# A change to a kernel

A Trainium2 kernel in raw Bass. Each change is traced through the code before it is run; then its result is given, and at the end why.

## The inputs

From the reference program:

~~~python
D_MODEL = 2048
BATCH = 1
SEQ = 512
DEPTH = 1
D_MIX = D_MODEL
SSM_WIDTH = D_MIX // 2
SSM_GROUP = 16
SSM_GROUPS = SSM_WIDTH // SSM_GROUP
SSM_STATE = 64
SSM_CHUNK = 128
DIFF_WIDTH = D_MIX // 4
DIFF_HEADS = 4
DIFF_HEAD_DIM = DIFF_WIDTH // (2 * DIFF_HEADS)
DIFF_V_DIM = 2 * DIFF_HEAD_DIM
XATTN_WIDTH = D_MIX - SSM_WIDTH - DIFF_WIDTH
XATTN_HEADS = 4
XATTN_HEAD_DIM = XATTN_WIDTH // XATTN_HEADS
MEM_TOKENS = 256
ROPE_THETA = 10000.0
Q_BLOCK = 128
NORM_EPS = 1e-6
MASK_VALUE = -1e30
_first_inputs = first_inputs
_narrow_inputs = first_inputs
CHUNK = 64
MIX_WIDTH = D_MODEL
CONV_WIDTH = MIX_WIDTH // 2
CONV_GROUPS = 16
CONV_K = 3
GLA_WIDTH = MIX_WIDTH - CONV_WIDTH
GLA_HEADS = 4
GLA_DK = GLA_WIDTH // 2
GLA_HEAD_K = GLA_DK // GLA_HEADS
GLA_HEAD_V = GLA_WIDTH // GLA_HEADS
GLA_RANK = 16
GLA_TAU = 16.0
EPS = 1e-6
SPLIT_SIZES = (CONV_WIDTH, CONV_WIDTH, CONV_WIDTH, CONV_WIDTH,
               GLA_DK, GLA_DK, GLA_WIDTH, GLA_WIDTH, GLA_RANK)
N_KV = 4
def setup_inputs(seed=0):
    out = dict(first_inputs(seed))
    for name, value in second_inputs(seed + 1).items():
        if name != "x":
            out[name + "_2"] = value
    for name, value in third_inputs(seed + 2).items():
        if name != "x":
            out[name + "_3"] = value
    return out
def setup_inputs(seed=0):
    import zlib
    import numpy as np
    out = dict(_drawn_inputs(seed))
    spreads = {}
    factors = {'norm_g_2': 8.0,
     'conv_b_2': 8.0,
     'gla_w_up_2': 8.0,
     'gla_b_gate_2': 64.0,
     'gla_norm_g_2': 49.886}
    for name, (base, spread) in spreads.items():
        noise = np.random.default_rng([zlib.crc32(name.encode()), seed]).standard_normal(out[name].shape)
        drawn = base * np.exp(spread * noise) if base else spread * noise
        out[name] = __import__('jax').numpy.asarray(drawn.astype(out[name].dtype))
    for name, factor in factors.items():
        out[name] = (out[name] * factor).astype(out[name].dtype)
    return out
~~~

## The kernel

This version passes the check below. Parts that the changes do not touch are left out, as marked.

~~~python
import concourse.bass as bass
from concourse import mybir
from contextlib import ExitStack
import math
F32 = mybir.dt.float32
F32R = mybir.dt.float32r
I32 = mybir.dt.int32
ALU = mybir.AluOpType
ACT = mybir.ActivationFunctionType
AX = mybir.AxisListType
P = 128
SEQ = 512
# ... lines 13 to 15 left out
NC = 512
EPS = 1e-6
NEG = -1e30
RING = 4
SLOT = 1024
# ... lines 21 to 38 left out
        self.full, self.free = full, free
        self.uses, self.freed = [0] * 8, [0] * 8
        self.at, self.turn = {}, {"P": 0, "S": 0, "N": 0}
    def plan(self, stage, key, pool, releases=1):
# ... lines 43 to 49 left out
        before = self.freed[b]
        self.freed[b] += releases
        self.at[stage, key] = (b, self.uses[b], before, self.freed[b])
    def bank(self, stage, key=0):
        return self.at[stage, key][0]
    def take(self, pe, stage, key=0):
        b, _, before, _ = self.at[stage, key]
        if before:
            pe.wait_ge(self.free[b], before)
    def filled(self, stage, key=0):
        b, use, _, _ = self.at[stage, key]
        return self.full[b], use
    def full_sem(self, stage, key=0):
        return self.full[self.at[stage, key][0]]
    def free_sem(self, stage, key=0):
        return self.free[self.at[stage, key][0]]
    def released(self, stage, key=0):
        b, _, _, after = self.at[stage, key]
        return self.free[b], after
    def half_released(self, stage, key=0):
        b, _, _, after = self.at[stage, key]
# ... lines 71 to 78 left out
def deal(script, steps):
    n, tiles, out, done = 0, sum(st[0] == "tile" for st in script), [], 0
    for st in script:
# ... lines 82 to 94 left out
DF_H, DF_D, DF_V = 4, 64, 128
XA_H, XA_D, MEM = 4, 128, 256
# ... lines 97 to 100 left out
def block1(K):
    nc, T, ps, bk = K.nc, K.T, K.ps, K.bk
# ... lines 103 to 113 left out
    mx, sums, rs = K.keep(2, 2), K.keep(4, 2), K.keep(2, 2)
# ... lines 115 to 180 left out
    col, c0 = {}, 0
# ... lines 182 to 186 left out
        st = ("tile", 1, name, i)
        if name == "mk":
            K.tile(st, [(WM, i * P, P)], "T", P, memT, MEM)
# ... lines 190 to 192 left out
            K.tile(st, [(WG, i * P, P)], "T", P, ych_hi, SEQ, kt=8, lo=ych_lo)
        else:
            K.tile(st, [(W, col[name] + i * P, P)], "T", P, h_hi, SEQ, lo=h_lo)
        return st
    script = [("x_rstd", 0), ("x_turn", 0), ("x_rstd", 1), ("x_turn", 1), ("x_parts", 0), ("x_rstd", 2), ("x_turn", 2),
              ("x_rstd", 3), ("x_turn", 3), ("b1_tables", 0), ("x_parts", 1), ("x_parts", 2), ("x_parts", 3), ("ss_0", 0)]
    ut = [tile("us", i) for i in range(S_C)]
    mt = [t_ for h in range(XA_H) for t_ in (tile("mk", h), tile("mv", h))]
    K.tiles[mt[0]]["after"] += [(("m_turn", tt), k4) for tt in range(2) for k4 in range(KT // 4)]
    gates = [tile("gd", h) for h in range(DF_H)] + [tile("gx", h) for h in range(XA_H)]
# ... lines 203 to 219 left out
    K.mids[qt[0][1]], K.mids[qt[0][2]] = [("rope", 0, 0)], [("rope", 0, 1)]
# ... lines 221 to 226 left out
    at = {u: n for n, u in enumerate(units)}
# ... lines 228 to 246 left out
        K.mids[tq] = [("vturn", h)] + attention_steps(n)
        script += [tq] + attention_steps(n + 1)
        K.mids[tk] = [("rope", h + 1, 0), p2.pop(0)]
        script += [tk] + attention_steps(n + 2)
        K.mids[tv] = [("rope", h + 1, 1), p2.pop(0)]
        script += [tv] + attention_steps(n + 3)
        n += 4
    K.mids[xt[0]] = [("vturn", DF_H - 1)] + attention_steps(n)
    script += [xt[0], p2.pop(0)] + attention_steps(n + 1)
    K.mids[xt[1]] = attention_steps(n + 2)
# ... lines 257 to 261 left out
        K.mids[t_] = attention_steps(n) if n < len(units) + 3 else []
# ... lines 263 to 269 left out
    K.mids[gs[7]] = K.mids[gs[7]] + [("ych_parts", 0)]
    K.wo_order[1] = [4, 5, 6, 7, 0, 1, 2, 3]
# ... lines 272 to 277 left out
    for st in script + [m for ms in K.mids.values() for m in ms]:
# ... lines 279 to 301 left out
    K.s_mem = s_mem
# ... lines 303 to 324 left out
        for tt in range(MEM // P):
# ... lines 326 to 343 left out
        K.par_count[1] = n
# ... lines 345 to 433 left out
    def turn_rows(pe, st, rows, scale):
        for k4 in range(KT // 4):
            bk.take(pe, st, k4)
            for j in range(4):
                kk = 4 * k4 + j
# ... lines 439 to 442 left out
        tt = st[1]
# ... lines 444 to 446 left out
        tt = st[1]
        pe.wait_ge(s_diag, TT + tt + 1)
        turn_rows(pe, st, mem_rows[:, tt, :], diag[:, tt, :])
    def first_tile_waits(pe, kk):
        if kk % 4 == 0:
            for tt in range(TT):
                pe.wait_ge(*bk.released(("x_turn", tt), kk // 4))
# ... lines 454 to 522 left out
        nc.tensor.matmul(ps(st), lhsT=perm[:, :], rhs=raw[:, j, :], start=True, stop=True).then_inc(bk.full_sem(st), 1)
# ... lines 524 to 526 left out
        for tt in range(TT):
# ... lines 528 to 578 left out
        for tt in range(TT):
# ... lines 580 to 632 left out
        tt = st[1]
        r1 = K.rstd[:, tt:tt + 1]
        if tt in x_square:
# ... lines 636 to 640 left out
        tt = st[1]
# ... lines 642 to 647 left out
    def act_x_parts(act, L, st):
        tt = st[1]
# ... lines 650 to 652 left out
        for k4 in range(KT // 4):
            act.wait_ge(*bk.filled(src, k4))
            for j in range(4):
                kk = 4 * k4 + j
# ... lines 657 to 676 left out
        L(nc.scalar.activation(pc_re, pc_re, ACT.Copy, scale=sgn[:, 1:2]))
        L(nc.scalar.activation(pc_im, pc_im, ACT.Copy, scale=-1.0))
        L.settle()
        act.sem_inc(s_pow, 1)
    def act_vturn(act, L, st):
# ... lines 682 to 685 left out
        nc.scalar.activation(v[:, h % 2, :, :], ps(st).rearrange("p (t c) -> p t c", c=P), ACT.Copy).then_inc(bk.free_sem(st), 1)
# ... lines 687 to 690 left out
    def act_sp_b(act, L, st):
        c = st[1]
        for j in range(2):
# ... lines 694 to 696 left out
            nc.scalar.activation(inm[:, 4 * j:4 * j + 4, :].rearrange("p g m -> p (g m)"), ps(st, ("i", j)),
                                 ACT.Copy).then_inc(bk.free_sem(st, ("i", j)), 1)
        for j in range(2):
# ... lines 700 to 704 left out
            nc.scalar.activation(krow[0:S_H, 4 * j:4 * j + 4, :].rearrange("p g m -> p (g m)"), ps(st, ("k", j))[0:S_H, :],
                                 ACT.Copy).then_inc(bk.free_sem(st, ("k", j)), 1)
    def act_sp_c(act, L, st):
        c = st[1]
        act.wait_ge(*bk.filled(st))
        nc.scalar.activation(vst[:, :, :, 4 * c:4 * c + 4].rearrange("p s b q -> p s q b"),
                             ps(st).rearrange("p (s q b) -> p s q b", s=2, b=S_B), ACT.Copy).then_inc(bk.free_sem(st), 1)
    def act_sp_d(act, L, st):
# ... lines 713 to 716 left out
        for r in range(2):
            act.wait_ge(*bk.filled(st, r))
            nc.scalar.activation(pairs_[:, :, r, :], ps(st, r)[:, 0:SEQ // 2].rearrange("p (q b) -> p q b", b=S_B),
                                 ACT.Copy).then_inc(bk.free_sem(st, r), 1)
# ... lines 721 to 724 left out
    def act_ych_parts(act, L, st):
        act.wait_ge(*bk.filled(("at_v", len(units) - 1)))
        act.wait_ge(s_gelu, S_C)
        for c in range(S_C):
            nc.scalar.activation(ych_hi[:, c, :], ych[:, c, :], ACT.Copy).then_inc(s_chi, 1)
# ... lines 730 to 745 left out
    def act_at_t(act, L, st):
# ... lines 747 to 752 left out
        nc.scalar.activation(pT[:, u % 2, 0:n], ps(st)[:, 0:n], ACT.Copy).then_inc(bk.free_sem(st), 1)
# ... lines 754 to 764 left out
    K.act_wo_row[1] = act_wo_row
# ... lines 766 to 770 left out
        for part in TWO_PI:
# ... lines 772 to 775 left out
    def vec_scale(vec, L, r1, no, rows=None):
# ... lines 777 to 785 left out
        nc.vector.tensor_scalar(diag[:, no % TT, :], K.ident[:, :], r1, None, ALU.mult).then_inc(s_diag, 1)
    def vec_x_rstd(vec, L, st):
        tt = st[1]
        if tt not in x_square:
# ... lines 790 to 792 left out
        tt = st[1]
        vec.wait_ge(*bk.filled(("x_turn", tt), KT // 4 - 1))
        vec_scale(vec, L, mem_rstd[:, tt:tt + 1], TT + tt)
    def vec_x_parts(vec, L, st):
        tt = st[1]
        src = ("x_turn", tt)
        for k4 in range(KT // 4):
            vec.wait_ge(*bk.half_released(src, k4))
            for j in range(4):
                kk = 4 * k4 + j
# ... lines 803 to 806 left out
        tt = st[1]
# ... lines 808 to 988 left out
    def vec_scan(vec, L, st):
        part = st[1]
# ... lines 991 to 1020 left out
    def vec_ych_parts(vec, L, st):
        for c in range(S_C):
            vec.wait_ge(s_chi, c + 1)
            nc.vector.tensor_tensor(ych_lo[:, c, :], ych[:, c, :], ych_hi[:, c, :], ALU.subtract).then_inc(s_clo, 1)
# ... lines 1025 to 1117 left out
    K.vec_wo_row[1] = vec_wo_row
    def vec_final(vec, L, st):
        tt = st[2]
# ... lines 1121 to 1126 left out
    K.y_base[1] = K.y_count
    K.y_count += KT
    K.mix_parts[1] = (K.A_parts.rearrange("p (k t) -> p k t", t=SEQ), K.B_parts.rearrange("p (k t) -> p k t", t=SEQ))
    K.sq_junk[1], K.wo_releases[1] = junk, 2
    K.wo_src[1] = (T["w_out"][0], yT)
    K.params[1] = pool_params
# ... lines 1133 to 1136 left out
    K.mix_wait[1] = mix_wait
    def glu_waits(pe, kk):
        pe.wait_ge(s_clo, kk + 1)
    K.tiles[ut[0]]["by_k"], K.tiles[glu[0]]["by_k"] = first_tile_waits, glu_waits
# ... lines 1141 to 1161 left out
def block2(K):
    nc, T, ps, bk = K.nc, K.T, K.ps, K.bk
# ... lines 1164 to 1176 left out
    K.norm_parts[2], K.norm_gain_wait[2] = norm_parts, norm_gain_wait
# ... lines 1178 to 1181 left out
    gd = a("b2_gd", NC)
# ... lines 1183 to 1192 left out
    w_up = a("w_up", C2_DK)
# ... lines 1194 to 1203 left out
    K.norm_gain[2] = (norm_g, None)
    col, c0 = {}, 0
    for n, w in (("ch", 1024), ("cb", 1024), ("cc", 1024), ("cz", 1024),
                 ("gq", 512), ("gk", 512), ("gv", 1024), ("gr", 1024), ("gd", 16)):
        col[n] = c0
        c0 += w
    def tile(name, i, mode="T", w=P):
        st = ("tile", 2, name, i)
        K.tile(st, [(T["w_in_2"][0], col[name] + i * w, w)], mode, w, h_hi, SEQ, lo=h_lo)
# ... lines 1213 to 1218 stand in the diff
        heads.append([tile("gk", h), tile("gq", h), tile("gv", h, "N", GLA_VD),
                      tile("gr", 2 * h), tile("gr", 2 * h + 1)])
# ... lines 1221 to 1229 left out
    for st in script:
# ... lines 1231 to 1242 left out
    s_up = K.sem("gate_weights_loaded")
# ... lines 1244 to 1249 left out
    def pool_params(pool):
        n = 0
        with nc.allow_non_contiguous_dma(reason="small per-channel parameters"):
# ... lines 1253 to 1261 left out
        K.par_count[2] = n
    def pool_norm(pool, st):
        _, _, tt = st
        g = K.blocks.index(2)
        if tt == 0:
# ... lines 1267 to 1272 stand in the diff
        else:
            pool.wait_ge(K.x_done, (g - 1) * TT + tt + 1)
# ... lines 1275 to 1279 left out
                pool.dma_start(X[:, tt, :], x_keep[tt * P:(tt + 1) * P, :]).then_inc(s_back, 16)
            pool.dma_start(fg, T["final_g_2"].partition_broadcast(P)).then_inc(s_fg, 16)
    def pe_gate(pe, st):
# ... lines 1283 to 1291 stand in the diff
        pe.wait_ge(s_kd, h + 1)
        bk.take(pe, st, "t")
        for tt in range(TT):
            mm = nc.tensor.transpose(ps(st, "t")[:, tt * P:(tt + 1) * P], kd[:, tt * P:(tt + 1) * P], K.ident[:, :])
        mm.then_inc(bk.full_sem(st, "t"), 1)
    def pe_u(pe, st):
# ... lines 1298 to 1301 left out
        for half in range(2):
            for par in range(2):
                bk.take(pe, st, (half, par))
                for j in range(2):
                    tt = 2 * half + j
                    rows = slice(par * GLA_CH, (par + 1) * GLA_CH)
# ... lines 1308 to 1328 left out
    def act_tile(act, L, st):
        _, _, name, i = st
        b = ps(st)
# ... lines 1332 to 1338 stand in the diff
            ins = nc.scalar.activation(q[:, i % 2, :], b, ACT.Copy, scale=GLA_K ** -0.5)
        elif name == "gk":
            if i >= 2:
                act.wait_ge(s_kd, i - 1)
            ins = nc.scalar.activation(k[:, i % 2, :], b, ACT.Copy)
        elif name == "gv":
            if i >= 2:
                act.wait_ge(*bk.filled(("gla_u", i - 2), (1, 1)))
            for half in range(2):
                act.wait_ge(*bk.filled(st, half))
                nc.scalar.activation(v[:, i % 2, 2 * half:2 * half + 2, :], ps(st, half).rearrange("p (t n) -> p t n", n=GLA_VD),
                                     ACT.Copy).then_inc(bk.free_sem(st, half), 1)
# ... lines 1351 to 1356 left out
        elif name == "ch":
# ... lines 1358 to 1361 left out
            ins = nc.scalar.activation(tmp_h[:, i % 2, :], b, ACT.Copy)
# ... lines 1363 to 1382 left out
    def act_kt(act, L, st):
# ... lines 1384 to 1387 left out
        nc.scalar.activation(kn.rearrange("p t n -> p (t n)"), ps(st, "t"), ACT.Copy).then_inc(bk.free_sem(st, "t"), 1)
# ... lines 1389 to 1436 left out
    def vec_gate(vec, L, st):
# ... lines 1438 to 1450 left out
        nc.vector.tensor_tensor(mn.rearrange("p (c l) -> p c l", l=GLA_CH),
                                b3[:, :, GLA_CH - 1:GLA_CH].to_broadcast([P, GLA_NC, GLA_CH]), b3,
                                ALU.subtract).then_inc(s_vec, 1)
# ... lines 1454 to 1497 left out
    K.act_wo_row[2], K.vec_wo_row[2] = K.act_wo_square, vec_wo_row
    def vec_final(vec, L, st):
        tt = st[2]
# ... lines 1501 to 1503 left out
    K.sq_junk[2] = K.hn[:, 1, :].rearrange("p (a c) -> p a c", c=NC)
    K.mix_parts[2] = (K.B_parts.rearrange("p (k t) -> p k t", t=SEQ), K.A_parts.rearrange("p (k t) -> p k t", t=SEQ))
    K.y_base[2] = K.y_count
    K.mix_wait[2] = lambda act, g: act.wait_ge(K.y_done, K.y_base[2] + KT)
    K.y_count += 16
    K.params[2] = pool_params
    K.stage("pool", norm2=pool_norm, wo2=pool_wo)
    K.wait_gain[2] = lambda vec: vec.wait_ge(s_par, K.par_count[2])
# ... lines 1512 to 1514 left out
    K.wo_src[2] = (T["w_out_2"][0], yT)
# ... lines 1516 to 1519 left out
N_H, N_G, N_HD = 16, 4, 64
# ... lines 1521 to 1523 left out
ADA_W = 1024
# ... lines 1525 to 1529 left out
    for part in range(ADA_PARTS):
        out += [("ada", part, kp) for kp in range(ADA_KP)] + [("ada_sum", part)]
    return out
def modulation(K):
    nc, T, ps, bk = K.nc, K.T, K.ps, K.bk
    cT, sc = K.keep(KT), K.keep(KT)
    b_ada, mod = K.keep(3 * KT), K.keep(3 * KT)
    K.mod = mod
# ... lines 1538 to 1542 left out
    K.s_mod = s_mod = K.sem("modulation_ready")
# ... lines 1544 to 1547 left out
    def pool_ada(pool, st):
        _, part, kp = st
# ... lines 1550 to 1554 left out
        pool.dma_start(slots[:, n % ADA_SLOTS, :],
                       T["w_ada_3"][0][kp * P:(kp + 1) * P, part * ADA_W:(part + 1) * ADA_W]).then_inc(s_load[n % ADA_SLOTS], 16)
# ... lines 1557 to 1560 left out
    def vec_ada(vec, L, st):
        _, part, kp = st
        if (part, kp) == (0, 0):
            vec.wait_ge(s_sc, 1)
        if part >= 1 and kp == 0:
            vec.wait_ge(*bk.filled(("ada_sum", part - 1)))
# ... lines 1567 to 1574 left out
        vec.wait_ge(s_used, ADA_KP * part + kp + 1)
    def pe_sum(pe, st):
        part = st[1]
        pe.wait_ge(s_used, ADA_KP * (part + 1))
# ... lines 1579 to 1583 left out
    def vec_sum(vec, L, st):
        part, n = st[1], ADA_W // P
# ... lines 1586 to 1591 left out
    for st in ada_stages():
        if st[0] == "ada_sum":
            K.uses[st] = [(0, "S", 1)]
    K.c_params = pool_params
# ... lines 1596 to 1599 left out
def block3(K):
    nc, T, ps, bk = K.nc, K.T, K.ps, K.bk
# ... lines 1602 to 1607 left out
        at = (slice(None), slice(4 * (k4 % 2), 4 * (k4 % 2) + 4), slice(tt * P, (tt + 1) * P))
        return h_hi[:, 4 * k4:4 * k4 + 4, tt * P:(tt + 1) * P], h_lo_f32[k4 // 2][at], h_lo[k4 // 2][at]
    K.norm_parts[3] = norm_parts
    K.norm_gain_wait[3] = lambda act, tt: act.wait_ge(s_bq, 1)
# ... lines 1612 to 1619 left out
    K.norm_gain[3] = (gain, K.mod[:, 0:KT])
# ... lines 1621 to 1623 left out
    gates = a("gates", TT, 56)
# ... lines 1625 to 1629 left out
    ksw, kws = a("ksw", 2, SEQ), a("kws", 2, SEQ)
# ... lines 1631 to 1634 left out
    mx, sums, coef = a("mx", 2, 4), a("sums", 2, 4), a("coef", 2, 4)
# ... lines 1636 to 1640 left out
    kvc = a2("kvc", N_G + 1, SEQ)
# ... lines 1642 to 1652 left out
    turned = x("turned", SEQ)
# ... lines 1654 to 1663 left out
    beside = s("gated", 6, SEQ)
    assert max(a.at[0], a2.at[0], s.at[0]) <= lo_at
    def gated(i):
        return beside[:, i, :] if i < 6 else K.reset[:, :] if i == 6 else yT[:, 7, :]
# ... lines 1668 to 1670 left out
    names = (("mx", M_W), ("mv", M_W), ("mo", M_W), ("mz", M_W), ("mi", M_H), ("mf", M_H), ("nq", N_H * N_HD),
             ("kc", 256), ("vc", 256), ("ks", 256), ("vs", 256), ("kw", 256), ("vw", 256), ("ng", 3 * N_H), ("nz", 1024))
    col, c0 = {}, 0
    for n, w in names:
        col[n] = c0
        c0 += w
    W = T["w_in_3"][0]
    def tile(name, i):
        st = ("tile", 3, name, i)
        pair = {"gates": ("mi", 0, 8, "ng", 48), "ksw": ("ks", 64, 64, "kw", 64), "kvc": ("kc", 64, 64, "vc", 64),
                "vv": ("vs", 64, 64, "vw", 64)}
        if name in pair:
            c1, step, w1, c2, w2_ = pair[name]
            srcs = [(W, col[c1] + i * step, w1), (W, col[c2] + i * step, w2_)]
        else:
            srcs = [(W, col[name] + i * P, P)]
        K.tile(st, srcs, "T", sum(w for _, _, w in srcs), h_hi, SEQ, lo=h_lo)
        return st
    def paired(st):
        K.tiles[st]["pool"] = "N"
# ... lines 1691 to 1696 stand in the diff
               NZ[1], ("cmp2", 0), ("mg_nat", 0)]
    G = [[tile("ksw", g), tile("vv", g), tile("nq", 2 * g), ("turn", "vv", g), tile("nq", 2 * g + 1)] for g in range(N_G)]
# ... lines 1699 to 1729 left out
    for st in [s_ for part in phase for s_ in part]:
# ... lines 1731 to 1746 left out
    K.wo_order[3] = [4, 5, 6, 7, 0, 1, 2, 3]
    K.wo_mids[3, 0] = {0: [num[3]], 2: [tr[3], ("mix_parts", 3, 3)], 4: [("wo_gate", 3, n) for n in range(4)]}
# ... lines 1749 to 1758 left out
    for st in script + late:
# ... lines 1760 to 1813 left out
    def pool_params(pool):
# ... lines 1815 to 1822 left out
        loads.append((qscale, T["c_qscale"]))
        loads += [(cw[:, 8 * j:8 * j + 8], vec_of(t("m_conv_w")[0, j:j + 1])) for j in range(M_TAPS)]
        loads += [(bias[n], vec_of(b_in[:, col[n]:col[n] + 1024])) for n in ("mx", "mo", "mv", "mz", "nq", "nz")]
        for name, lo, hi in (("ksw", "ks", "kw"), ("kvc", "kc", "vc"), ("vv", "vs", "vw")):
            for r, c in ((0, lo), (64, hi)):
                loads.append((bias[name][r:r + 64, :], b_in[:, col[c]:col[c] + 256].rearrange("o (g d) -> d (o g)", d=64)))
        for r, c, w in ((0, "mi", 8), (8, "ng", 48)):
            loads.append((bias["gates"][r:r + w, :], b_in[:, col[c]:col[c] + w].rearrange("o k -> k o")))
        with nc.allow_non_contiguous_dma(reason="small per-channel parameters"):
            for dst, src in loads:
                pool.dma_start(dst, src).then_inc(s_par, 16)
                n += 16
        K.par_count[3] = n
    def pool_norm(pool, st):
        _, blk, tt = st
# ... lines 1838 to 1846 left out
    def pool_tile(pool, st):
        _, _, name, i = st
        if name == "ksw":
# ... lines 1850 to 1852 left out
            pool.dma_start(kws[0:64, i % 2, :], ksw[64:128, i % 2, :]).then_inc(s_swap[i % 2], 16)
            pool.dma_start(kws[64:128, i % 2, :], ksw[0:64, i % 2, :]).then_inc(s_swap[i % 2], 16)
# ... lines 1855 to 1874 left out
                pool.dma_start(X[:, tt, :], x_keep[tt * P:(tt + 1) * P, :]).then_inc(s_back, 16)
            pool.dma_start(K.work[:, 2 * D:3 * D], T["final_g_3"].partition_broadcast(P)).then_inc(s_fg, 16)
    def pe_turn(pe, st):
# ... lines 1878 to 1886 stand in the diff
        for key, c in (("i", 0), ("f", M_H)):
            bk.take(pe, st, key)
            for tt in range(TT):
                mm = nc.tensor.transpose(ps(st, key)[0:M_H, tt * P:(tt + 1) * P], gates[:, tt, c:c + M_H], K.ident[:, :])
            mm.then_inc(bk.full_sem(st, key), 1)
    def pe_mg_nat(pe, st):
# ... lines 1893 to 1895 left out
        for i, r in enumerate((ra, rt, re)):
            for tt in range(TT):
                mm = nc.tensor.transpose(ps(st, "n")[:, (i * TT + tt) * M_H:(i * TT + tt + 1) * M_H],
                                         r[0:M_H, tt * P:(tt + 1) * P], K.ident[0:M_H, 0:M_H])
        mm.then_inc(bk.full_sem(st, "n"), 1)
        bk.take(pe, st, "d")
        for h in range(M_H):
            mm = nc.tensor.matmul(ps(st, "d")[:, h * M_NC:(h + 1) * M_NC], lhsT=K.ident[0:M_H, h:h + 1].to_broadcast([M_H, P]),
                                  rhs=wst[0:M_H, M_CH - 1::M_CH], start=True, stop=True)
        mm.then_inc(bk.full_sem(st, "d"), 1)
    def pe_cmp(pe, st):
        for i in range(N_G):
            pe.wait_ge(*bk.released(("tile", 3, "kvc", i)))
# ... lines 1909 to 1938 left out
    def pe_nsa_s(pe, st):
        g, j, qb = pairs[st[1]]
        nk = (qb + 1) * P
        if (j, qb) == (0, 0):
            pe.wait_ge(s_swap[g % 2], 32 * (g // 2 + 1))
            pe.wait_ge(*bk.released(("tile", 3, "ksw", g)))
# ... lines 1945 to 2013 left out
        for m, key in ((0, "q"), (1, "k")):
# ... lines 2015 to 2031 left out
        for key, r in (("m", negM), ("w", wst)):
# ... lines 2033 to 2035 left out
        for key in ("q", "k"):
# ... lines 2037 to 2039 left out
        for tt in range(TT):
# ... lines 2041 to 2056 left out
    def pe_ml_n(pe, st):
# ... lines 2058 to 2060 left out
        for tt in range(TT):
            bk.take(pe, st, tt)
            o = ps(st, tt)[:, 0:M_HD + 1]
            mm = nc.tensor.matmul(o, lhsT=Pm[:, tt * P:(tt + 1) * P], rhs=vx[h % 2][:, tt, :], start=True, stop=False,
                                  skip_group_check=True)
# ... lines 2066 to 2082 left out
    def act_tile(act, L, st):
# ... lines 2084 to 2091 left out
        if name == "ksw" and i >= 2:
# ... lines 2093 to 2102 left out
        if name in ("vv", "mv", "gates"):
# ... lines 2104 to 2108 left out
        if name in ("gates", "kvc") and i == 0:
            act.wait_ge(s_par, K.par_count[3])
            act.wait_ge(s_bq, 1)
        act.wait_ge(*bk.filled(st))
# ... lines 2113 to 2118 stand in the diff
            ins = nc.scalar.activation(ksw[:, i % 2, :], b, ACT.Identity, bias=bias["ksw"][:, i:i + 1])
        elif name == "nq":
            ins = nc.scalar.activation(qT[(i // 2) % 2][i % 2], b, ACT.Identity, bias=bias["nq"][:, i:i + 1],
# ... lines 2122 to 2129 left out
    def act_turn(act, L, st):
# ... lines 2131 to 2137 left out
        if name == "gates":
            L(nc.scalar.activation(gates[:, :, 0:8], rows[:, :, 0:8], ACT.Copy))
            ins = nc.scalar.activation(gates[:, :, 8:56], rows[:, :, 8:56], ACT.Sigmoid)
        elif name == "vv":
            ins = nc.scalar.activation(vv[:, i % 2, :, :], rows, ACT.Copy)
        else:
            ins = nc.scalar.activation(vx[(i // 2) % 2][:, :, (i % 2) * P:(i % 2 + 1) * P], rows, ACT.Copy)
# ... lines 2145 to 2155 left out
    def act_mg_exp(act, L, st):
# ... lines 2157 to 2161 left out
        nc.scalar.activation(negM[r, :], rM[r, :], ACT.Copy, scale=-1.0).then_inc(s_gate, 1)
# ... lines 2163 to 2171 left out
    def act_cmp2(act, L, st):
# ... lines 2173 to 2182 left out
        nc.scalar.activation(vcmp[:, :, :], ps(st, "v")[:, 0:N_G * N_HD].rearrange("p (g d) -> p g d", d=N_HD),
                             ACT.Copy).then_inc(bk.free_sem(st, "v"), 1)
# ... lines 2185 to 2197 left out
    def act_nsa_ct(act, L, st):
# ... lines 2199 to 2202 left out
        nc.scalar.activation(cT[:, gj % 2, :, :], ps(st)[:, 0:2 * P].rearrange("p (h q) -> p h q", q=P),
                             ACT.Copy).then_inc(bk.free_sem(st), 1)
    def act_nsa_t(act, L, st):
# ... lines 2206 to 2209 left out
        for i in (0, 1):
            act.wait_ge(*bk.filled(st, i))
            nc.scalar.activation(pT[:, i, 0:nk], ps(st, i)[:, 0:nk], ACT.Copy).then_inc(bk.free_sem(st, i), 1)
    def act_ml_qk(act, L, st):
        h = st[1]
        for key, dst, sc in (("q", mq, 1.0), ("k", mk, M_HD ** -0.5)):
            for e in range(2):
# ... lines 2217 to 2220 left out
                nc.scalar.activation(dst[:, e, :], ps(st, (key, e)), ACT.Copy, scale=sc).then_inc(bk.free_sem(st, (key, e)), 1)
# ... lines 2222 to 2224 left out
        for tt in range(TT):
# ... lines 2226 to 2233 left out
        for tt in range(TT):
# ... lines 2235 to 2238 left out
        L = K.vlane[0]
# ... lines 2240 to 2242 left out
    def vec_tile(vec, L, st):
        _, _, name, i = st
        b = ps(st)
        if name == "kvc" and i == 0:
# ... lines 2247 to 2250 left out
            nc.vector.tensor_copy(kvc[:, N_G, 0:C_LEN], pos).then_inc(s_pos, 1)
# ... lines 2252 to 2280 left out
    def vec_mg_rows(vec, L, st):
# ... lines 2282 to 2295 left out
        nc.vector.tensor_tensor(ra[r, :], ps(st, "i")[r, :], rb[r, :], ALU.subtract).then_inc(bk.free_sem(st, "i"), 1)
# ... lines 2297 to 2347 left out
        two = lambda ap: ap.rearrange("p (b h) -> p b h", h=2)
# ... lines 2349 to 2462 left out
        for tt in range(TT):
# ... lines 2464 to 2478 left out
        for tt in range(TT):
# ... lines 2480 to 2511 left out
    def act_wo_gate(act, L, st):
# ... lines 2513 to 2516 left out
        nc.scalar.activation(gate_sb[:, n * NC:(n + 1) * NC], ps(st, "g"), ACT.Copy).then_inc(bk.free_sem(st, "g"), 1)
# ... lines 2518 to 2528 left out
    K.act_wo_row[3], K.vec_wo_row[3] = K.act_wo_square, vec_wo_row
    def vec_final(vec, L, st):
        tt = st[2]
# ... lines 2532 to 2546 left out
    K.sq_junk[3] = K.hn[:, 1, :].rearrange("p (a c) -> p a c", c=NC)
    K.mix_parts[3] = (K.A_parts.rearrange("p (k t) -> p k t", t=SEQ), K.B_parts.rearrange("p (k t) -> p k t", t=SEQ))
# ... lines 2549 to 2577 left out
class Kit:
# ... lines 2579 to 2600 left out
    def arena(self, start=0, base=None):
        at = [start]
        region = self.work if base is None else base
# ... lines 2604 to 2614 left out
        return take
    def stage(self, eng, **fns):
        self.at[eng].update(fns)
# ... lines 2618 to 2624 stand in the diff
        return t, self.sb(name + "_parts", *dims, dt=F32R)
    def after_norm(self, st, blk, rows=TT):
        self.tiles[st]["after"] += [(("norm", blk, tt), k4) for tt in range(rows) for k4 in range(KT // 4)]
def build(nc, T, out, blocks):
    with ExitStack() as ctx:
# ... lines 2630 to 2638 left out
        ring, ring_lo = K.rounded("ring", RING, SLOT)
        ring_hi = K.sb("ring_hi", RING, SLOT, dt=F32R)
        K.work, K.work_parts = K.rounded("work", WORK)
        K.ident = K.sb("ident", P)
# ... lines 2643 to 2653 left out
        full = [K.sem(f"bank{i}_full") for i in range(8)]
# ... lines 2655 to 2658 left out
        s_hi, s_lo = K.sem("weight_upper_ready"), K.sem("weight_lower_ready")
# ... lines 2660 to 2701 left out
        def vec_rms(vec, L, st):
# ... lines 2703 to 2715 left out
            if kind == "in":
                nc.vector.tensor_scalar(K.row_scale[blk][:, tt, :], K.ident[:, :], r, None, ALU.mult).then_inc(s_hn, 1)
        block_of = BLOCKS
        script = []
        for b in blocks:
            part = block_of[b](K)
            if b == 2 and 3 in blocks:
                modulation(K)
                K.modulated = True
                part = deal(part, ada_stages())
# ... lines 2726 to 2797 left out
        split_no = {st[1:]: n for n, st in enumerate([st for st in script if st[0] == "split"])}
        for st in script:
# ... lines 2800 to 2802 left out
            elif st[0] == "tile":
                t = K.tiles[st]
                for half in range(2 if t["mode"] == "N" and t["w"] > P else 1):
                    bk.plan(st, half, t["pool"], t["releases"])
# ... lines 2807 to 2811 left out
            for key, pool, releases in K.uses.get(st, []):
                bk.plan(st, key, pool, releases)
        def mix_src(blk, g):
# ... lines 2815 to 2826 stand in the diff
                    dmas.append((view(ring)[:, :, at:at + width],
                                 w[k0 * P:(k0 + t["per"]) * P, c0:c0 + width].rearrange("(k p) c -> p k c", p=P)))
                    at += width
                last = bk.filled(st, 1 if t["mode"] == "N" and t["w"] > P else 0)
                subs = slot_subs(st)
            elif st[0] in K.slot_src:
                view = lambda r, i=i: r[:, i, :]
                dmas = K.slot_src[st[0]](st, sub, ring[:, i, :])
                last, subs = K.slot_used[st[0]](st, sub), 1
            else:
# ... lines 2837 to 2839 left out
                view = lambda r, i=i, width=width: r[:, i, :].rearrange("p (k c) -> p k c", c=width)
                subs = slot_subs(st)
                at, deep = (K.wo_order[st[1]][sub], 2 * P) if subs == 8 else (sub, 4 * P)
                dmas = [(view(ring), w[at * deep:(at + 1) * deep, cols].rearrange("(k p) c -> p k c", p=P))]
# ... lines 2844 to 2850 left out
            slot_of[st, sub], slot_value[st, sub], slot_view[st, sub] = i, count[i], view
# ... lines 2852 to 2863 left out
        def columns(ap, kk, tt=None):
            if isinstance(ap, tuple):
                ap, kk = ap[kk // 8], kk % 8
            if len(ap.shape) == 4:
                return ap[:, :, kk, :] if tt is None else ap[:, tt, kk, :]
            return ap[:, kk, :] if tt is None else ap[:, kk, tt * P:(tt + 1) * P]
        block = ctx.enter_context(nc.Block())
        @block.sync
        def _(sp):
            sp.dma_start(K.ident[:, :], T["c_ident"]).then_inc(K.s_const, 16)
# ... lines 2874 to 2900 left out
        def _(pe):
            pe.wait_ge(K.s_const, const_total)
            pe.wait_ge(s_made, 2)
            for st in script:
                if st in inner:
                    continue
                if st[0] == "norm":
                    tt = st[2]
                    pe.wait_ge(s_hn, hn_at[st] + 1)
                    for k4 in range(KT // 4):
                        bk.take(pe, st, k4)
                        for j in range(4):
                            kk = 4 * k4 + j
                            mm = nc.tensor.matmul(K.ps(st, k4)[:, j * P:(j + 1) * P], lhsT=X[:, tt, kk * P:(kk + 1) * P],
                                                  rhs=K.row_scale[st[1]][:, tt, :], start=True, stop=True)
                        mm.then_inc(bk.full_sem(st, k4), 1)
                elif st[0] == "tile":
                    t = K.tiles[st]
# ... lines 2919 to 2924 left out
                    subs, w, per = slot_subs(st), t["w"], t["per"]
                    if t["bias"] is not None:
                        for tt in range(t["n"] // P):
                            nc.tensor.matmul(K.ps(st)[:, tt * P:tt * P + w], lhsT=K.ones[0:1, :], rhs=t["bias"],
                                             start=(tt == 0), stop=False, skip_group_check=True)
                    for sub in range(subs):
                        split = is_split(st, sub)
                        if split:
                            pe.wait_ge(s_lo, split_no[st, sub] + 1)
                            hi, lo = slot_view[st, sub](ring_hi), slot_view[st, sub](ring_lo)
                        else:
                            pe.wait_ge(*K.slot_loaded(st, sub))
                            hi = slot_view[st, sub](ring)
                        for j in range(per):
# ... lines 2939 to 2951 stand in the diff
                                        if w > P:
                                            o = K.ps(st, tt // 2)[:, (tt % 2) * w:(tt % 2 + 1) * w]
                                        else:
                                            o = K.ps(st)[:, tt * P:tt * P + w]
                                        opens = tt % 2 == 0 if w > P else tt == 0
                                        mm = nc.tensor.matmul(o, lhsT=columns(ap, kk, tt), rhs=wp[:, j, :],
                                                              start=first and opens and t["bias"] is None, stop=end, skip_group_check=True)
# ... lines 2959 to 2967 left out
                elif st[0] == "wo":
# ... lines 2969 to 2974 left out
                    for sub in range(subs):
# ... lines 2976 to 2978 left out
                        pe.wait_ge(s_lo, split_no[st, sub] + 1)
                        hi, lo = slot_view[st, sub](ring_hi), slot_view[st, sub](ring_lo)
                        for j in range(deep):
                            kk, no = deep * at + j, deep * sub + j
                            for tt in range(TT):
                                rows = slice(tt * P, (tt + 1) * P)
                                for m, (y, w) in enumerate(((yhi, hi), (yhi, lo), (ylo, hi))):
                                    mm = nc.tensor.matmul(K.ps(st, tt)[:, 0:width], lhsT=y[:, kk, rows], rhs=w[:, j, :],
                                                          start=(no == 0 and m == 0), stop=(no == KT - 1 and m == 2),
                                                          skip_group_check=True)
# ... lines 2989 to 2995 left out
                elif st[0] == "wor":
# ... lines 2997 to 3001 left out
                    for sub in (2 * half, 2 * half + 1):
                        if tt == 0:
                            pe.wait_ge(s_lo, split_no[owner, sub] + 1)
                        hi, lo = slot_view[owner, sub](ring_hi), slot_view[owner, sub](ring_lo)
                        for j in range(4):
                            kk = 4 * sub + j
                            for m, (y, w) in enumerate(((yhi, hi), (yhi, lo), (ylo, hi))):
                                mm = nc.tensor.matmul(K.ps(key, tt)[:, 0:256], lhsT=y[:, kk, rows], rhs=w[:, j, :],
                                                      start=(kk == 0 and m == 0), stop=(kk == KT - 1 and m == 2),
                                                      skip_group_check=True)
# ... lines 3012 to 3018 left out
        def _(act):
# ... lines 3020 to 3022 left out
            for st in script:
# ... lines 3024 to 3029 left out
                elif st[0] == "norm_gain":
# ... lines 3031 to 3035 left out
                    for k4 in (2 * h, 2 * h + 1):
                        act.wait_ge(*bk.filled(src, k4))
                        whole = K.norm_parts[blk](k4, tt)[1]
                        for j in range(4):
                            kk = 4 * k4 + j
# ... lines 3041 to 3049 left out
                elif st[0] == "split":
                    key = st[1:]
                    act.wait_ge(*K.slot_loaded(*key))
                    nc.scalar.activation(slot_view[key](ring_hi), slot_view[key](ring), ACT.Copy).then_inc(s_hi, 1)
# ... lines 3054 to 3062 left out
        def _(vec):
# ... lines 3064 to 3067 left out
            for st in script:
# ... lines 3069 to 3074 left out
                elif st[0] == "norm_lo":
# ... lines 3076 to 3079 left out
                    for k4 in (2 * h, 2 * h + 1):
                        hi, whole, lo = K.norm_parts[blk](k4, tt)
                        vec.wait_ge(*bk.half_released(src, k4))
                        L(nc.vector.tensor_copy(hi, whole))
                        L.settle()
                        nc.vector.tensor_tensor(lo, whole, hi, ALU.subtract).then_inc(bk.free_sem(src, k4), 1)
                elif st[0] == "rms":
                    vec_rms(vec, L, st)
# ... lines 3088 to 3095 stand in the diff
                    yhi, ylo = K.mix_parts[blk]
                    for two, src in mix_src(blk, g):
                        nc.vector.tensor_tensor(ylo[:, two, :], src, yhi[:, two, :], ALU.subtract).then_inc(s_ylo, 1)
# ... lines 3099 to 3136 left out
~~~

## The check

Each version is built for the chip and then run in the instruction-level simulator with its race detector on. The run must end, and the outputs must be finite and agree with the reference within bounds. A version can fail by a data race, a semaphore race, a deadlock, NaN or inf, wrong values, a read of memory that it has not written, or a refusal by the build. The simulator fills memory that was never written with NaN and refuses most reads of bytes that still belong to an earlier tile.

## Change 1, to the kernel above

~~~diff
--- before.py
+++ after.py
@@ -1213,6 +1213,7 @@
         return st
     script = [("norm", 2, tt) for tt in range(TT)]
     script.append(tile("gd", 0, w=16))
+    K.tiles[script[-1]]["beside"] = 16
     K.after_norm(script[-1], 2)
     heads = []
     for h in range(GLA_H):
@@ -1267,6 +1268,7 @@
             if g > 0:
                 pool.wait_ge(K.y_done, K.y_base[1] + KT)
             pool.dma_start(w_up[0:16, :], T["gla_w_up_2"][0]).then_inc(s_up, 16)
+            pool.dma_start(w_up[16:32, :], T["gla_w_up_2"][0]).then_inc(s_up, 16)
             pool.dma_start(K.reset[:, :], T["c_reset"].partition_broadcast(P)).then_inc(s_up, 16)
         if g == 0:
             pool.wait_ge(K.s_x[tt], 16)
@@ -1283,9 +1285,9 @@
         h = st[1]
         pe.wait_ge(*bk.released(("tile", 2, "gd", 0)))
         if h == 0:
-            pe.wait_ge(s_up, 32)
+            pe.wait_ge(s_up, 48)
         bk.take(pe, st, "x")
-        nc.tensor.matmul(ps(st, "x"), lhsT=w_up[0:16, h * P:(h + 1) * P], rhs=gd[0:16, :], start=True,
+        nc.tensor.matmul(ps(st, "x"), lhsT=w_up[0:32, h * P:(h + 1) * P], rhs=gd[0:32, :], start=True,
                          stop=True).then_inc(bk.full_sem(st, "x"), 1)
     def pe_kt(pe, st):
         h = st[1]
@@ -1332,7 +1334,7 @@
         if name in ("gd", "gq", "gk", "gv", "gr", "ch", "cz"):
             act.wait_ge(*bk.filled(st))
         if name == "gd":
-            ins = nc.scalar.activation(gd[0:16, :], b[0:16, :], ACT.Copy)
+            ins = nc.scalar.activation(gd[0:32, :], b[0:32, :], ACT.Copy)
         elif name == "gq":
             if i >= 2:
                 act.wait_ge(*bk.filled(("gla_o", i - 2), 1))
@@ -1691,6 +1693,7 @@
         return st
     script = ([] if K.modulated else ada_stages()) + [("norm", 3, tt) for tt in range(TT)]
     script.append(tile("gates", 0))
+    K.tiles[script[-1]]["beside"] = 64
     K.after_norm(script[-1], 3)
     NZ, MZ = [tile("nz", i) for i in range(8)], [tile("mz", i) for i in range(8)]
     script += [tile("kvc", 0), ("turn", "gates", 0), tile("kvc", 1), ("mg_rows", 0), tile("kvc", 2), ("mg_scan", 0), tile("kvc", 3), ("mg_exp", 0), NZ[0], ("cmp", 0),
@@ -1878,9 +1881,15 @@
         _, name, i = st
         pe.wait_ge(*bk.released(("tile", 3, name, i)))
         bk.take(pe, st)
-        w = K.tiles["tile", 3, name, i]["w"]
+        w, beside_at = (K.tiles["tile", 3, name, i][n] for n in ("w", "beside"))
         for tt in range(TT):
-            mm = nc.tensor.transpose(ps(st)[:, tt * P:tt * P + w], turned[0:w, tt * P:(tt + 1) * P], K.ident[0:w, 0:w])
+            if beside_at is None:
+                mm = nc.tensor.transpose(ps(st)[:, tt * P:tt * P + w], turned[0:w, tt * P:(tt + 1) * P], K.ident[0:w, 0:w])
+            else:
+                for at in (0, beside_at):
+                    r = slice(at, at + w)
+                    mm = nc.tensor.matmul(ps(st)[:, tt * P:tt * P + w], lhsT=turned[r, tt * P:(tt + 1) * P], rhs=K.ident[r, r],
+                                          start=tt == 0 and at == 0, stop=at > 0, skip_group_check=True)
         mm.then_inc(bk.full_sem(st), 1)
     def pe_mg_rows(pe, st):
         pe.wait_ge(*bk.released(("turn", "gates", 0)))
@@ -2113,6 +2122,9 @@
         if name in ("gates", "vv", "mv"):
             w = K.tiles[st]["w"]
             ins = nc.scalar.activation(turned[0:w, :], b[0:w, :], ACT.Identity, bias=bias[name][0:w, i:i + 1])
+            if name == "gates":
+                L(ins)
+                ins = nc.scalar.activation(turned[64:64 + w, :], b[64:64 + w, :], ACT.Copy)
         elif name == "kvc":
             ins = nc.scalar.activation(kvc[:, i, :], b, ACT.Identity, bias=bias["kvc"][:, i:i + 1])
         elif name == "ksw":
@@ -2618,7 +2630,7 @@
     def tile(self, st, srcs, mode, w, act, n, kt=KT, bias=None, after=(), releases=1, lo=None,
              lo_from=0, full=None):
         self.tiles[st] = dict(srcs=srcs, mode=mode, w=w, act=act, n=n, kt=kt, bias=bias, after=list(after),
-                              releases=releases, lo=lo, per=SLOT // max(w, P), lo_from=lo_from, full=full, pool="P", by_k=None)
+                              releases=releases, lo=lo, per=SLOT // max(w, P), lo_from=lo_from, full=full, pool="P", beside=None, by_k=None)
     def rounded(self, name, *dims):
         with self.nc.sbuf_tensor(name, [P, *dims], F32) as t:
             pass
@@ -2815,12 +2827,17 @@
             two = slice(2 * g, 2 * g + 2)
             return K.mix_src[blk](g) if blk in K.mix_src else [(two, K.wo_src[blk][1][:, two, :])]
         slot_of, slot_value, slot_view, count, loads = {}, {}, {}, [0] * RING, []
+        slot_beside, slot_both = {}, {}
         parts = 0
         for n, (st, sub) in enumerate(slots):
             i = n % RING
             if st[0] == "tile":
                 t = K.tiles[st]
-                view = lambda r, i=i, t=t: r[:, i, :].rearrange("p (k c) -> p k c", c=max(t["w"], P))[:, :, 0:t["w"]]
+                part = lambda r, i, t, c0, c1: r[:, i, :].rearrange("p (k c) -> p k c", c=max(t["w"], P))[:, :, c0:c1]
+                view = lambda r, i=i, t=t, part=part: part(r, i, t, 0, t["w"])
+                if t["beside"] is not None:
+                    slot_beside[st, sub] = lambda r, i=i, t=t, part=part: part(r, i, t, t["beside"], t["beside"] + t["w"])
+                    slot_both[st, sub] = lambda r, i=i, t=t, part=part: part(r, i, t, 0, t["beside"] + t["w"])
                 dmas, at = [], 0
                 for w, c0, width in t["srcs"]:
                     k0 = sub * t["per"]
@@ -2939,13 +2956,15 @@
                             kk = sub * per + j
                             if t["by_k"]:
                                 t["by_k"](pe, kk)
-                            passes = [(hi, t["act"]), (hi, t["lo"]), (lo, t["act"])] if split else \
+                            both = slot_both[st, sub](ring_hi) if t["beside"] is not None else None
+                            passes = [(both, t["act"]), (both, t["lo"])] if both is not None else \
+                                [(hi, t["act"]), (hi, t["lo"]), (lo, t["act"])] if split else \
                                 [(hi, t["act"] if t["full"] is None else t["full"])]
                             for n, (wp, ap) in enumerate(passes):
                                 first = kk == 0 and n == 0
                                 end = kk == t["kt"] - 1 and n == len(passes) - 1
                                 if t["mode"] == "T":
-                                    mm = nc.tensor.matmul(K.ps(st)[0:w, 0:t["n"]], lhsT=wp[:, j, :], rhs=columns(ap, kk),
+                                    mm = nc.tensor.matmul(K.ps(st)[0:w + (t["beside"] or 0), 0:t["n"]], lhsT=wp[:, j, :], rhs=columns(ap, kk),
                                                           start=first, stop=end)
                                 else:
                                     for tt in range(t["n"] // P):
@@ -3088,8 +3107,8 @@
                 elif st[0] == "split":
                     key = st[1:]
                     vec.wait_ge(s_hi, split_no[key] + 1)
-                    nc.vector.tensor_tensor(slot_view[key](ring_lo), slot_view[key](ring), slot_view[key](ring_hi),
-                                            ALU.subtract).then_inc(s_lo, 1)
+                    lo = slot_beside[key](ring_hi) if key in slot_beside else slot_view[key](ring_lo)
+                    nc.vector.tensor_tensor(lo, slot_view[key](ring), slot_view[key](ring_hi), ALU.subtract).then_inc(s_lo, 1)
                 elif st[0] == "mix_parts":
                     _, blk, g = st
                     vec.wait_ge(s_yhi, mix_upto[st])
~~~

### Trace

1. Hunks in order.
- 1213: the block-2 tile "gd" (w=16) gets `beside` = 16.
- 1267: a second DMA fills `w_up[16:32, :]`, +16 on `s_up`.
- 1283: the `s_up` wait goes 32 to 48; the gate matmul contracts over 32 partitions of `w_up` and `gd`.
- 1332: ScalarE copies `b[0:32, :]` into `gd[0:32, :]`.
- 1691: the block-3 tile "gates" (w = 8 + 48 = 56) gets `beside` = 64.
- 1878: `pe_turn` for "gates" replaces each transpose by two accumulating matmuls, from `turned[0:56]` and `turned[64:120]`, into one bank `ps(st)`.
- 2113: a second activation writes `turned[64:120, :]` from `b[64:120, :]`.
- 2618: default `beside=None`.
- 2815: views `slot_beside` (columns beside to beside+w) and `slot_both` (columns 0 to beside+w).
- 2939: two passes with `both` as lhsT; the output has w + beside partitions.
- 3088: VectorE writes the low part into `ring_hi` beside the high part instead of into `ring_lo`.

2. Slot geometry. `per=SLOT // max(w, P)` = 1024 // 128 = 8, and each k row has 128 columns. For "gd": high part 0:16, low part 16:32, both 0:32. For "gates": high 0:56, low 64:120, both 0:120. All views stay under 128 columns, so nothing is out of bounds.

3. Arithmetic of "gd". lhsT `both[:, j, :]` is [128, 32], the output `K.ps(st)[0:32, 0:512]`. Partitions 0:16 collect hi·h_hi + hi·h_lo, partitions 16:32 collect lo·h_hi + lo·h_lo. `start=first` is true only at kk=0, n=0; `end` at kk=15, n=1. Columns 0:16 come from the ScalarE split, 16:32 from the VectorE split, so every lhsT column is written. The gate matmul with `w_up` repeated on 16:32 sums both halves. The values agree with the old three passes plus one small term. This assumes the tile is split; `is_split` is left out. The split subtract writes columns 16:32 while reading 0:16 of `ring_hi`: disjoint bytes, all operands from partition 0.

4. `s_up`. Three DMAs of 16 give 48, and `pe.wait_ge(s_up, 48)` is the full count. Is there a second waiter, for `K.reset`, still at 32? If so, 32 could be met by two of three DMAs, or by parts of all three. The lines of `vec_gate` (1438 to 1450) are left out; no printed line waits on 32.

5. Reuse of `ring_hi` by a new writer. VectorE now writes `ring_hi` in slot i. It first does `vec.wait_ge(s_hi, split_no[key] + 1)`; `s_hi` follows the ScalarE write of the same slot, which follows `K.slot_loaded`. Whatever freed the slot for ScalarE therefore precedes the VectorE write. PE reads after `pe.wait_ge(s_lo, split_no[st, sub] + 1)`, which covers both writes. The later overwrite by ScalarE follows the load that waits for PE's use of the slot; the chain holds.

6. The gap in "gates". `both` covers columns 0:120. ScalarE writes `slot_view[key](ring_hi)`, columns 0:56; VectorE writes 64:120. Columns 56:64 get no write for this tile. Were they ever written? `ring_hi = K.sb("ring_hi", RING, SLOT, dt=F32R)` is one tensor with four slots. Blocks 1 and 2 run many split tiles with w=128, and split "wo" slots, each writing all 1024 columns of a slot under that name. By block 3 every slot holds finite earlier weights. The read is of written bytes, ordered behind `s_hi` by ScalarE's earlier completions. The stale columns produce PSUM partitions 56:64, which no printed line reads: the activations take `b[0:56]` and `b[64:120]`. This suspicion closes provided earlier blocks ran; the inputs carry `_2` and `_3` names, so three blocks do.

7. ScalarE evacuation of "gates". `L(ins)` wraps the first activation; the second becomes `ins`, which carries the release in left-out lines. The two writes touch disjoint partitions of `turned`, and the Trainium skill, page "PSUM — Partial Sum Buffer", gives the ScalarE queue as strict FIFO. The second operand starts at partition 64 on both sides with 56 partitions, fp32 read of PSUM. The bias is added once, on the high half. Earlier readers of the `turned` bytes are covered by waits that precede both activations: those under `if name in ("vv", "mv", "gates")`, left out, and `act.wait_ge(*bk.filled(st))`.

8. Flags in `pe_turn`. tt=0, at=0: start true, clears the written-bits of the bank on all four quadrants (M=128), writes columns 0:56. tt=0, at=64: adds onto 0:56. tt=1, at=0: start false, columns 128:184, bits clear, overwrites; at=64 adds. tt=3 does the same on 384:440. Issued one after another, the sum hi + lo is right, and `mm.then_inc` sits on the last matmul.

9. Row tiles in `pe_turn`. The first matmul takes `turned[0:56]` and `K.ident[0:56, 0:56]`, starting at partition 0. The second takes `turned[64:120]` and `K.ident[64:120, 64:120]`, starting at partition 64. The Trainium skill, page "TensorE: Matmul & The Clock Gate", says the row tile position follows the start partition of the operands, and that matmuls in distinct row groups run concurrently. K=56 fits a 64-row tile, so these are row tiles (0, 0) and (64, 0) of one tiling mode. Both write `ps(st)[:, tt * P:tt * P + w]`: the same bank, the same 128 partitions, the same 56 columns. Is anything between them? The loop `for at in (0, beside_at)` has no wait and no increment; the only increment is `mm.then_inc(bk.full_sem(st), 1)` after all eight. The Trainium skill, page "PSUM — Partial Sum Buffer", states that different row tiles may not access one bank at the same time, that software must synchronise them, and that such writes raise the collision error at four or more fp32 columns. Here 56 columns are written, and the tile alternates seven times in the bank. The removed transpose used partition 0 only, one row tile. Elsewhere `pe_u` takes a separate bank per `par` (`bk.take(pe, st, (half, par))`) for rows 0:64 and 64:128. Finding: an unordered pair of TensorE writes into one bank, first at tt=0.

10. Legality. lhsT [56, 128], rhs [56, 56], output 56 fp32 columns inside a bank; start partition 64 is an allowed tile position. The dtype of `gd`, `w_up` and `turned` is unchanged. The float32r output of the VectorE subtract matches `ring_lo`. No new buffer or bank is planned, and no wait was removed.

11. Weighing. Block 2 should run clean on the printed lines; only a left-out waiter on `s_up` could disturb it. The gap of step 6 reads written bytes. The conflict of step 9 stands on every schedule, since no semaphore separates the two row tiles. The forecast is a PSUM bank conflict at the first ("turn", "gates", 0) pair.

Verdict before the run: it fails with a data race (chance of passing: 27 in 100).

### Result

The version failed with a data race.

~~~text
PsumBankConflict: PSUM bank conflict (core 0): PE WRITE(bank6) and the earlier PE WRITE(bank6) both use PSUM bank 6, partitions 0-31, and nothing orders them: the earlier instruction is PE instruction #8519 and engine PE is only synchronized with PE instructions through #8470. PSUM collision: two Tensor Engine matmuls from different row tiles (stationary operands at SBUF partitions 0 and 64, tiling mode 64x128) write the same PSUM bank quadrant (partitions 0-127 and 0-127) without ordering. The PE array runs different row tiles of one tiling mode concurrently; on trn2 this is NRT error 1004 (PSUM_COLLISION) at 4 or more fp32 columns per matmul and silently wrong sums at 1-2 columns.
Prior Instruction I-11342 :  PE Matmult wait:S[bank6_free]>=78 out=[dt.float32@bank6_set:[[512, 128], [1, 56]]] in=[dt.float32@ident_set:[[128, 56], [1, 56]], dt.float32@X_set+7179:[[8192, 56], [1, 128]]] start_tensor_calc=True stop_tensor_calc=False tile_size=(64, 128) tile_position=(0, 0) 
Current Instruction I-11343 :  PE Matmult out=[dt.float32@bank6_set:[[512, 128], [1, 56]]] in=[dt.float32@ident_set+8256:[[128, 56], [1, 56]], dt.float32@X_set+531467:[[8192, 56], [1, 128]]] start_tensor_calc=False stop_tensor_calc=True tile_size=(64, 128) tile_position=(64, 0) 
~~~

## Trying a fix

Step 9 found this: I-11342 at tile_position (0, 0) and I-11343 at (64, 0) are the `at` = 0 and 64 matmuls into bank6. Contracting both over `turned[0:120]`, with `K.ident` columns selecting the half, keeps the sum in one row tile.

~~~diff
--- before.py
+++ after.py
@@ -1888,6 +1888,6 @@
             else:
                 for at in (0, beside_at):
-                    r = slice(at, at + w)
-                    mm = nc.tensor.matmul(ps(st)[:, tt * P:tt * P + w], lhsT=turned[r, tt * P:(tt + 1) * P], rhs=K.ident[r, r],
+                    r = slice(0, beside_at + w)
+                    mm = nc.tensor.matmul(ps(st)[:, tt * P:tt * P + w], lhsT=turned[r, tt * P:(tt + 1) * P], rhs=K.ident[r, at:at + w],
                                           start=tt == 0 and at == 0, stop=at > 0, skip_group_check=True)
         mm.then_inc(bk.full_sem(st), 1)
~~~

All eight matmuls start at partition 0 with 120 rows, so queue order suffices; identity columns 0:56 and 64:120 still add high and low. The new risk is `turned[56:64]`, which gets no write for "gates": the message places `turned` inside `X_set`, whose values the norm matmuls already read on PE, so zero weights should meet finite, ordered bytes. Semaphore counts stay unchanged. Left-out split rules or a later fault remain the main doubt. Chance of passing: 85 in 100.

The patched version passed the check.

The run confirms that no bank conflict is reported and that reading `turned[56:64]` against the zeros of `K.ident` is accepted (those zeros are in the moving operand; `turned` is the stationary one, so the try's "zero weights" names the wrong operand); it does not show which earlier write left those bytes, and the patched version was not run on a chip. The patch cures the fault: both products still accumulate in PSUM, now in one row tile. It gives up the narrower contraction of 56 rows and relies on finite bytes in rows 56:64 of `turned`.

## Why change 1 failed

The rule stands in the message and in the Trainium skill, page "PSUM — Partial Sum Buffer", which agree: different row tiles of one tiling mode must not write one bank and quadrant at once, and at four or more fp32 columns the chip raises error 1004. With 56 columns, that error is what a chip would be expected to give (not run). Before the change, every transpose in `pe_turn` started at partition 0, one row tile, so queue order was enough.

The trace in hindsight. Step 9 decided it. Steps 3 (`is_split`), 4 (a second waiter on `s_up`), 5 (what frees a slot) and 7 (waits guarding `turned`) rested on left-out lines. The failing run reached block 3's turn without a report from block 2, and the patched version passed whole, so the checker found no fault in any of them; the read of columns 56:64 in step 6 was also accepted. The outputs of the patched version, which depend on the sums of steps 3 and 8, lay within bounds; the matmuls of step 8 ran there in their patched form only. The trace named no second fault, and none showed.

To carry over. When a change adds matmuls whose operands start at different partitions (here 0 and 64, contracting 56 rows), check whether they write the same PSUM bank and quadrant; TensorE queue order does not separate different row tiles of one tiling mode, so they need a wait or an explicit drain between them, separate banks or quadrants, or one shared row tile.
